# A change to a kernel

A Trainium2 kernel in raw Bass. Each change is traced through the code before it is run; then its result is given, and at the end why.

## The inputs

From the reference program:

~~~python
D_MODEL = 1024
BATCH = 1
SEQ = 256
DEPTH = 2
CHUNK = 64
NORM_EPS = 1e-6
A_HEAD_DIM = 64
A_WIDTH = D_MODEL // 2
A_HEADS = A_WIDTH // A_HEAD_DIM
A_DECAY_LORA = 64
A_ICLR_LORA = 64
A_VRES_LORA = 32
A_GATE_LORA = 128
A_GN_EPS = 64e-5
B_HEAD_DIM = 128
B_WIDTH = D_MODEL // 2
B_HEADS = B_WIDTH // B_HEAD_DIM
B_CONV = 4
EVEN_IN = 3 * A_WIDTH + 4 * B_WIDTH + 2 * B_HEADS
MIX_WIDTH = A_WIDTH + B_WIDTH
C_HEAD_DIM = 64
C_HEADS = D_MODEL // C_HEAD_DIM
C_WIDTH = C_HEADS * C_HEAD_DIM
C_WINDOW_CHUNKS = 8
C_MAX_REL = 256
D_FF = 4 * D_MODEL
PLE_DIM = 256
N_EVEN = (DEPTH + 1) // 2
N_ODD = DEPTH // 2
GRID_W = 64
CTX_LEN = 256
HEAD_DIM = 64
Q_BLOCK = 128
ROPE_THETA = 10000.0
EPS = 1e-6
MIX_HALF = D_MODEL // 2
NA_HEADS = MIX_HALF // HEAD_DIM
NA_WIN_R = 8
NA_WIN_C = 16
DA_VDIM = 2 * HEAD_DIM
DA_HEADS = MIX_HALF // DA_VDIM
GQA_Q_HEADS = MIX_HALF // HEAD_DIM
GQA_KV_HEADS = GQA_Q_HEADS // 4
HY_WIDTH = MIX_HALF
HY_EMB_DIM = 33
HY_FILTER_ORDER = 64
def setup_inputs(seed=0):
    out = dict(first_inputs(seed))
    for name, value in second_inputs(seed + 1).items():
        if name != "x":
            out[name + "_2"] = value
    return out
def setup_inputs(seed=0):
    import zlib
    import numpy as np
    out = dict(_drawn_inputs(seed))
    spreads = {}
    factors = {'rwkv_w1': 5.432,
     'rwkv_w2': 5.354,
     'rwkv_k_k': 3.618,
     'rwkv_ln_g': 2.963,
     'rwkv_ln_b': 6.437,
     'gdn_norm_g': 2.847,
     'attn_q_g': 8.0,
     'attn_k_g': 8.0,
     'ffn_conv_b_2': 8.0,
     'na_q_gain_2': 8.0,
     'na_k_gain_2': 8.0,
     'na_rpb_2': 200.0,
     'da_q_gain_2': 8.0,
     'da_k_gain_2': 8.0,
     'da_lambda_q1_2': 8.0,
     'da_lambda_k1_2': 6.979,
     'da_lambda_q2_2': 8.0,
     'da_lambda_k2_2': 8.0,
     'da_subln_gain_2': 6.721,
     'gqa_q_gain_2': 8.0,
     'gqa_k_gain_2': 8.0,
     'hy_conv_b_2': 5.446,
     'hy_freq_2': 8.0}
    for name, (base, spread) in spreads.items():
        noise = np.random.default_rng([zlib.crc32(name.encode()), seed]).standard_normal(out[name].shape)
        drawn = base * np.exp(spread * noise) if base else spread * noise
        out[name] = jnp.asarray(drawn.astype(out[name].dtype))
    for name, factor in factors.items():
        out[name] = (out[name] * factor).astype(out[name].dtype)
    return out
~~~

## The kernel

This version passes the check below. Parts that the changes do not touch are left out, as marked.

~~~python
from contextlib import ExitStack
import math
import numpy as np
import concourse.bass as bass
from concourse import mybir
ACT = mybir.ActivationFunctionType
ALU = mybir.AluOpType
AX = mybir.AxisListType
F32 = mybir.dt.float32
P = 128
D = 1024
KT = D // P
SEQ = 256
CH = 64
# ... lines 15 to 80 left out
    tt = np.arange(n)[:, None].astype(np.float64)
# ... lines 82 to 116 left out
def slot_plan(names):
    spare = range(names.index(ADA[0]), names.index(ADA[-1]) + 1)
    users, slots, before = {}, [], []
    for i in range(len(names)):
        allowed = list(range(RING)) + ([RING] if i in spare else [])
        s = min(allowed, key=lambda s: (users.get(s, [-1])[-1], -s if s == RING else s))
# ... lines 123 to 128 left out
    at, out = 0, {}
# ... lines 130 to 139 left out
    at, out = 0, {}
# ... lines 141 to 154 left out
class Steps:
# ... lines 156 to 158 left out
    def one(self):
        self.n += self.by
        return self.by
    def wait_ge(self, sem, n):
        key = str(sem)
        if n > self.seen.get(key, 0):
            self.eng.wait_ge(sem, n)
            self.seen[key] = n
    def mark(self, *names):
        for name in names:
            self.marks[name] = (self.done, self.n)
def build(nc, T, out, counts):
    with ExitStack() as ctx:
        def sb(name, shape):
            return ctx.enter_context(nc.sbuf_tensor(name, shape, F32))
        def sem(name):
            return ctx.enter_context(nc.semaphore(name))
        tensor_done, scalar_done, vector_done = sem("tensor_done"), sem("scalar_done"), sem("vector_done")
# ... lines 177 to 181 left out
        for k, v in counts.items():
            if k != "unknown" and k != "banks":
                marks[k] = (sems[v[0]], v[1])
        banks = counts.setdefault("banks", {})
# ... lines 186 to 200 left out
        PS = [ctx.enter_context(nc.psum_tensor(f"bank{i}", [P, 512], F32)) for i in range(8)]
# ... lines 202 to 227 left out
        WAT = {name: i for i, (name, _) in enumerate(PLAN)}
        SLOTS, BEFORE = slot_plan([name for name, _ in PLAN])
        SUMMED = {name for name, _ in PLAN if name.startswith(("down", "up", "cdown")) or name in ("wout0", "wout1", "qkv0", "qkv1", "qkv2", "qkv3","win3", "win4", "win0", "win1") or name.startswith("cup") and not name.endswith(".0")}
        def at(name):
            if name not in marks:
                unknown.add(name)
                return 0
            return marks[name][1]
# ... lines 236 to 239 left out
        def open_bank(name, b=None):
# ... lines 241 to 246 left out
            if state["last"][b]:
                reader, n = marks.get("read " + state["last"][b], (scalar_done, 0))
                pe.wait_ge(reader, n)
            state["last"][b] = name
            banks[name] = b
            return PS[b]
        def full(e, name):
            e.wait_ge(tensor_done, at(name))
            return PS[banks.get(name, 0)]
# ... lines 256 to 352 left out
        def pe_seven(label, chunks, lhs, SA, TB, ready, bank=None, between={}):
            pss, ws = {}, {}
            k0 = [sum(kt for _, kt in chunks[:n]) for n in range(len(chunks))]
            for n, j in seven_order(chunks):
# ... lines 357 to 362 left out
                w0, w1 = ws[n, 0], ws.get((n, 1))
# ... lines 364 to 420 left out
        def act_seven(label, U):
            copy_out(act, f"{label} m1", U)
# ... lines 423 to 455 left out
        def pe_seven_rows(label, names, groups, S, T, act_of, n, seq=None, between={}):
# ... lines 457 to 464 left out
            for q, j in seq:
# ... lines 466 to 485 left out
                for i, m in enumerate(ms):
# ... lines 487 to 530 left out
        def act_seven_copy(label, q, j, dst):
            act.wait_ge(tensor_done, at(f"{label} p{q}.{j}"))
            activation(dst, PS[banks.get(f"{label} {'x' if j == 1 else 'z'}{q}", 0)][:, :], ACT.Copy).then_inc(scalar_done, act.one())
            act.mark(f"{label} m{j} out{q}")
        def dve_seven_q(label, q, M5):
            dve.wait_ge(scalar_done, at(f"{label} m5 out{q}"))
            dve.wait_ge(tensor_done, at(f"{label} p{q}.7"))
            tt(M5, M5, PS[banks.get(f"{label} w{q}", 0)][:, :], ALU.add).then_inc(vector_done, dve.one())
# ... lines 539 to 547 left out
        def dve_seven_gated(label, U, E, tiles, gate, ready):
# ... lines 549 to 551 left out
            def place(d, t, h):
                c = slice(h * 512, (h + 1) * 512)
# ... lines 554 to 586 left out
        def pe_turn(label, srcs, b=None):
            ps = open_bank(label, b)
            for i, s in enumerate(srcs):
# ... lines 590 to 592 left out
        def copy_out(e, label, dst, src=None):
            ps = full(e, label)
            s = ps[:, :] if src is None else src(ps)
            if e is act:
                nc.scalar.activation(dst, s, ACT.Copy).then_inc(e.done, e.one())
            else:
                nc.vector.tensor_copy(dst, s).then_inc(e.done, e.one())
            e.mark("read " + label)
# ... lines 601 to 604 left out
        tt = nc.vector.tensor_tensor
# ... lines 606 to 643 left out
        def pe_pairs(label, steps, PB, between={}):
            n = len(steps)
            for i in range(n + 3):
                if i < n:
# ... lines 648 to 650 left out
                    for pair in zip(*u["scores"]):
                        for s, (a, b, q, k) in enumerate(pair):
                            last[s] = mm(ps[s][:, a:b], q, k, True, not u["table"])
                    for pair in zip(*u["table"]):
                        for s, (a, b, table) in enumerate(pair):
# ... lines 656 to 661 left out
                if 2 <= i < n + 2:
                    j = i - 2
                    u = steps[j]
                    for s in range(1 if u["lam"] else 2):
                        pe.wait_ge(vector_done, at(f"{label} p{j}.{s}"))
                        ps = open_bank(f"{label} pt{j}.{s}", u["turn_bank"][s])
                        for c, a in enumerate(u["turn"]):
# ... lines 669 to 685 left out
        def act_pairs(label, steps, PB, between={}):
            n = len(steps)
            for i in range(n + 3):
                if i < n:
# ... lines 690 to 693 left out
                    for s in range(2):
                        ps = full(act, f"{label} s{i}.{s}")
                        act.wait_ge(vector_done, at(f"{label} max{i}.{s}"))
                        for p, (a, b) in enumerate(u["parts"]):
# ... lines 698 to 706 left out
                if 2 <= i < n + 2:
# ... lines 708 to 711 left out
                    copy_out(act, f"{label} pt{j}.0", u["pt"][0], u["view"])
                    act.mark(f"{label} pt out{j}.0")
                if i >= 3 and steps[i - 3]["pv"] and not steps[i - 3]["lam"]:
                    u = steps[i - 3]
                    copy_out(act, f"{label} o{i - 3}", u["out"], lambda ps: ps[:, 0:u["out"].shape[-1]])
                if i >= 3 and steps[i - 3]["lam"]:
                    u, st = steps[i - 3], pair_stats(i - 3)
                    ps = full(act, f"{label} o{i - 3}")
                    for p, (o, col) in enumerate(u["out"]):
                        activation(o, ps[:, p * P:(p + 1) * P], ACT.Copy, scale=st[:, 8 + p:9 + p]).then_inc(scalar_done, act.one())
                    act.mark(f"read {label} o{i - 3}")
        def dve_pairs(label, steps, PB, lam=None, sums=None, junk=None, between={}):
            n = len(steps)
            for i in range(n + 4):
                if i < n:
                    u, st = steps[i], pair_stats(i)
                    np_ = len(u["parts"])
                    for s in range(2):
                        ps = full(dve, f"{label} s{i}.{s}")
                        if u["added"]:
                            if i >= 3:
                                dve.wait_ge(tensor_done, at(f"{label} turned{i - 3}"))
                            for p, ((a, b), table) in enumerate(zip(u["parts"], u["added"][s])):
# ... lines 735 to 743 left out
                if 1 <= i < n + 1:
# ... lines 745 to 750 left out
                    if u["lam"]:
                        stt(st[:, 12:12 + np_], st[:, 4:4 + np_], lam, st[:, 8 + np_:8 + 2 * np_], ALU.mult, ALU.mult).then_inc(vector_done, dve.one())
                        dve.wait_ge(vector_done, dve.n)
                        for p, (a, b) in enumerate(u["parts"]):
# ... lines 755 to 757 left out
                    else:
                        for s in range(2):
                            for p, (a, b) in enumerate(u["parts"]):
# ... lines 761 to 763 left out
                if 2 <= i < n + 2 and not steps[i - 2]["lam"]:
# ... lines 765 to 768 left out
                    copy_out(dve, f"{label} pt{j}.1", u["pt"][1], u["view"])
# ... lines 770 to 772 left out
                if i >= 4 and steps[i - 4]["lam"]:
# ... lines 774 to 776 left out
                    for p, (o, col) in enumerate(u["out"]):
# ... lines 778 to 780 left out
        R, KF, VF, AV, KK, WI, WN, TMP = (ar.take(4, SEQ) for _ in range(8))
        YA, GA, YB = (ar.take(2, 512) for _ in range(3))
        base1 = ar.at
        VT, AT_, BT, KTM = (ar.take(2, 512) for _ in range(4))
        WK = ar.take(10, 1024)
# ... lines 786 to 792 left out
        def own(ap, n=16):
            return ap[:, 0:n * CH].rearrange("p (a c) -> p a c", c=CH)
        WKF = flat(WK)
        MRB, MRK, LT1, XI1, XT1 = (own(WK[:, j]) for j in range(5))
        spare_slot = WKF[:, 6144:10240]
        HALF = [slice(CH * i, CH * i + CH) for i in range(2)]
# ... lines 799 to 804 left out
        VN1 = YA.rearrange("p t c -> p (t c)").rearrange("p (g c) -> p g c", g=4)
        LVT = flat(WN).rearrange("p (t c) -> p t c", t=2)
        LAK = MRK
        MASKED1 = [own(flat(T1[:, g]), 8) for g in range(2)]
        LX1 = [own(flat(T1[:, 2 + g]), 8) for g in range(2)]
# ... lines 810 to 821 left out
        DT, EG, QK, LT2 = own(flat(KF), 8), w8(VF), own(flat(AV), 8), own(flat(KK), 8)
        GW, BW, BB = w8(YB), own(flat(KK), 8), own(flat(YB), 8)
        SQ8 = w8(AV)
        KTQ = HT[:, 4:8, SEQ:2 * SEQ]
        XI2, XT2 = own(WK[:, 5, 0:512], 8), own(WK[:, 5, 512:1024], 8)
        MASKED2, LX2 = [own(flat(T1[:, 2]), 8)], [own(flat(T1[:, 4]), 8)]
        KBP, KD = w8(WN), w8(AT_)
        QD, WT = (WK[:, j].rearrange("p (a c) -> p a c", a=8) for j in (4, 1))
        UB = flat(KF).rearrange("p (t c) -> p t c", t=2)
# ... lines 831 to 841 left out
        def heads_of(ap, half):
            return ap.rearrange("p (g h c) -> p h g c", h=2, c=64)[:, half]
        def pe_lx(label, k, g, masked, XI):
# ... lines 845 to 848 left out
            for n in range(8):
                for r in HALF:
# ... lines 851 to 853 left out
        def pe_xlx(label, k, g, lx, XT):
# ... lines 855 to 858 left out
            if k < 5:
                ps = open_bank(lab + " XLX")
                for n in range(8):
                    for r in HALF:
# ... lines 863 to 867 left out
            for n in range(8):
                for r in HALF:
# ... lines 870 to 872 left out
        def act_lx(label, k, g, lx):
            copy_out(act, f"{label} {k}.{g} LX", lx[g], lambda ps: own(ps, 8))
        def dve_inverse_first(label, g, LT, XT, XI):
            s = slice(8 * g, 8 * g + 8)
# ... lines 877 to 888 left out
        def dve_grow(label, k, g, XI, XT):
            n, M_ = (f"{label} {k}.{g} XLX", XI) if k < 5 else (f"{label} {k}.{g} XLXt", XT)
            ps = full(dve, n)
            tt(M_[:, 8 * g:8 * g + 8, :], M_[:, 8 * g:8 * g + 8, :], own(ps, 8), ALU.add).then_inc(vector_done, dve.one())
# ... lines 893 to 898 left out
        def pe_ada(q):
            if q == 0:
                open_bank("ada")
                state["held"] = banks["ada"]
            ps = PS[banks["ada"]]
# ... lines 904 to 960 left out
        def pe_lora_up():
            pe.wait_ge(scalar_done, at("lora hid"))
            w = weight("lora_out")[:, 0:1536].rearrange("p (k c) -> p k c", k=3)
            for h in range(2):
                ps = [open_bank(f"lora up{i}.{h}") for i in range(2)]
                for j in range(2):
                    m = 2 * h + j
                    for i in range(2):
                        r = slice(64 * i, 64 * i + 64)
# ... lines 970 to 983 left out
        def pe_scores(n, a, b):
            ps = [open_bank(f"{n}{h}") for h in range(2)]
            for t in range(2):
                for g in range(4):
                    for h, i in ((0, 0), (1, 1), (0, 1), (1, 0)):
                        c, to = slice(t * P + CH * i, t * P + CH * i + CH), slice((4 * t + g) * CH, (4 * t + g + 1) * CH)
                        last = mm(ps[h][HALF[i], to], a[HALF[h], g, c], b[HALF[h], g, c], True, True)
# ... lines 991 to 1030 left out
        def pe_logits_turned():
            pe.wait_ge(scalar_done, at("read ab wide"))
            ps = open_bank("ab")
            for i, pick in enumerate((K("ada_sum")[:, 0:8], K("pair_pick"))):
# ... lines 1035 to 1047 left out
        def pe_bnorm_spread():
            pe.wait_ge(vector_done, at("bqk inv"))
            ps = [open_bank(f"bqk wide{c}") for c in range(4)]
            for c in range(4):
                r = slice(32 * c, 32 * c + 32)
# ... lines 1053 to 1055 left out
        def pe_decay():
# ... lines 1057 to 1067 left out
            for n in range(8):
                for r in HALF:
# ... lines 1070 to 1072 left out
        def pe_bscores():
# ... lines 1074 to 1078 left out
            for n, o in (("kkb", 4), ("qkb", 0)):
                ps = open_bank(n)
                for t in range(2):
                    for h in range(4):
                        for i in range(2):
                            c, to = slice(t * P + CH * i, t * P + CH * i + CH), slice((4 * t + h) * CH, (4 * t + h + 1) * CH)
                            last = mm(ps[HALF[i], to], cv(4 + h)[:, c], cv(o + h)[:, c], True, True)
                last.then_inc(tensor_done, pe.one())
                pe.mark(n)
        def pe_chunk_in(c):
            rb, cols = 64 * (c % 2), slice(c * 64, c * 64 + 64)
            pe.wait_ge(vector_done, at(f"state{c - 1}"))
            ps = [open_bank(f"sa{c}.{half}") for half in range(2)]
            for g in range(4):
                for j, Q in enumerate((APT, R)):
                    for half in range(2):
                        r = slice(64 * half, 64 * half + 64)
                        last = mm(ps[half][rb:rb + 64, j * 256 + g * 64:j * 256 + g * 64 + 64], Q[r, g, cols],
                                  ST[r, g * 64:g * 64 + 64], True, True)
            last.then_inc(tensor_done, pe.one())
            pe.mark(f"sa{c}.0", f"sa{c}.1")
        def pe_chunk_out(c):
            t, rb = c // 2, 64 * (c % 2)
            pe.wait_ge(vector_done, at(f"sa out{c}"))
            if c < 3:
                ps = open_bank(f"ds{c}")
                for hd in range(8):
                    g, r = hd // 2, 64 * (hd % 2)
                    o = ps[r:r + 64, g * 64:g * 64 + 64]
                    mm(o, BT[rb:rb + 64, t, hd * 64:hd * 64 + 64], SAs[rb:rb + 64, hd * 64:hd * 64 + 64], True, False)
                    last = mm(o, KTM[rb:rb + 64, t, hd * 64:hd * 64 + 64], VT[rb:rb + 64, t, hd * 64:hd * 64 + 64], False, True)
                last.then_inc(tensor_done, pe.one())
                pe.mark(f"ds{c}")
            ps = open_bank(f"y{c}")
            for hd in range(8):
                o = ps[rb:rb + 64, hd * 64:hd * 64 + 64]
                n = slot8(t, hd)
                mm(o, MRB[rb:rb + 64, n, :], SAs[rb:rb + 64, hd * 64:hd * 64 + 64], True, False)
                last = mm(o, MRK[rb:rb + 64, n, :], VT[rb:rb + 64, t, hd * 64:hd * 64 + 64], False, True)
            last.then_inc(tensor_done, pe.one())
            pe.mark(f"y{c}")
# ... lines 1120 to 1125 stand in the diff
            last.then_inc(tensor_done, pe.one())
            pe.mark(f"vn{c}")
            state["ob"] = open_bank(f"ob{c}")
            for h in range(4):
                mm(state["ob"][r, h * P:(h + 1) * P], QD[:, t * 4 + h, r], SB_[:, h, :], h == 0, False)
        def pe_bchunk_out(c):
            t, r = c // 2, slice(64 * (c % 2), 64 * (c % 2) + 64)
            pe.wait_ge(vector_done, at(f"vn out{c}"))
            if c < 3:
                ps = open_bank(f"dsb{c}")
                for h in range(4):
                    last = mm(ps[:, h * P:(h + 1) * P], KD[r, t * 4 + h, :], VNb[r, h * P:(h + 1) * P], True, True)
                last.then_inc(tensor_done, pe.one())
                pe.mark(f"dsb{c}")
            ps = state["ob"] if c > 0 else open_bank(f"ob{c}")
            for h in range(4):
                last = mm(ps[r, h * P:(h + 1) * P], QK[r, t * 4 + h, :], VNb[r, h * P:(h + 1) * P], c == 0, True)
            last.then_inc(tensor_done, pe.one())
            pe.mark(f"ob{c}")
        def pe_mix():
            pe_feature_block("rkv1", "raw k")
            w = weight("lora_in")[:, 0:2048].rearrange("p (k c) -> p k c", k=KT)
            pe.wait_ge(vector_done, at("lora mixed1"))
            ps = open_bank("lora")
            for k in range(KT):
                for i in range(2):
                    r = slice(64 * i, 64 * i + 64)
                    last = mm(ps[r, 0:SEQ], w[:, k, r], MIXED[i][:, k, :], k == 0, k == KT - 1)
            last.then_inc(tensor_done, pe.one())
            pe.mark("lora wa")
            pe.wait_ge(vector_done, at("lora mixed2"))
            for k in range(KT):
                last = mm(ps[:, SEQ:512], w[:, k, P:SEQ], MIXED[2][:, k, :], k == 0, k == KT - 1)
# ... lines 1159 to 1164 left out
            def spread_keys():
                pe.wait_ge(vector_done, at("kk inv"))
                ps = [open_bank(f"kk wide{g}") for g in range(4)]
                for g in range(4):
                    r = slice(32 * g, 32 * g + 32)
# ... lines 1170 to 1184 left out
            def own_values():
                pe.wait_ge(vector_done, at("lak ready"))
                pe.wait_ge(scalar_done, at("vt out"))
                for t in range(2):
                    ps = open_bank(f"lv{t}")
                    for hd in range(8):
                        for r in HALF:
# ... lines 1192 to 1224 left out
            for t in range(2):
                ps = open_bank(f"u{t}")
                for hd in range(8):
                    for r in HALF:
# ... lines 1229 to 1232 left out
            for t in range(2):
                for g in range(4):
                    for h, i in ((0, 0), (1, 1), (1, 0), (0, 1)):
                        hd, to = 2 * g + h, slice((4 * t + g) * CH, (4 * t + g + 1) * CH)
                        last = mm(ps[i][HALF[h], to], AT_[HALF[i], t, hd * 64:hd * 64 + 64], XT1[HALF[i], slot8(t, hd), :], True, True)
# ... lines 1238 to 1256 left out
            for t in range(2):
                ps = open_bank(f"ub{t}")
                for h in range(4):
                    for r in HALF:
                        last = mm(ps[r, h * P:(h + 1) * P], XT2[r, t * 4 + h, :], CVV[r, (4 * t + h) * P:(4 * t + h + 1) * P], True, True)
                last.then_inc(tensor_done, pe.one())
                pe.mark(f"ub{t}")
            ps = [open_bank(f"wb{i}") for i in range(2)]
            for n in range(8):
                for i, r in enumerate(HALF):
                    last = mm(ps[i][:, n * CH:(n + 1) * CH], KBP[r, n, :], XT2[r, n, :], True, True)
            last.then_inc(tensor_done, pe.one())
            pe.mark("wb0", "wb1")
# ... lines 1270 to 1287 left out
        def act_mix():
# ... lines 1289 to 1313 left out
            for t in range(2):
                copy_out(act, f"gate a{t}", GA[:, t, :])
# ... lines 1316 to 1328 left out
            for h in range(2):
                copy_out(act, f"lt{h}", LT1[:, 8 * h:8 * h + 8, :], lambda ps: own(ps, 8))
            act.mark("lt out")
            for n, dst in (("at", AT_), ("bt", BT), ("kt", KTM), ("vt", VT)):
                for t in range(2):
                    copy_out(act, f"{n}{t}", dst[:, t, :])
                act.mark(n + " out")
            act_bq(0)
            for k in range(1, 6):
# ... lines 1338 to 1343 left out
                if k == 2:
                    for t in range(2):
                        copy_out(act, f"lv{t}", LVT[:, t, :])
                    act.mark("lv out")
                if k == 3:
                    copy_out(act, "ab wide", ABW)
# ... lines 1350 to 1356 left out
                    activation(CVQK, CVQK, ACT.Silu).then_inc(scalar_done, act.one())
                    act.wait_ge(scalar_done, act.n)
                    activation(SQ2, CVQK, ACT.Square).then_inc(scalar_done, act.one())
                    act.mark("bqk sq")
                if k == 4:
                    for t in range(2):
                        ps = full(act, f"gate b.{t}")
                        activation(GB[:, t, :], ps[:, :], ACT.Silu).then_inc(scalar_done, act.one())
                        act.mark(f"read gate b.{t}")
                    act.wait_ge(vector_done, at("conv5"))
                    activation(CVV, CVV, ACT.Silu).then_inc(scalar_done, act.one())
                    act.mark("v silu")
                    ps = full(act, "bqk ss")
                    activation(INVG, ps[:, :], ACT.Sqrt, bias=K("eps")).then_inc(scalar_done, act.one())
                    act.mark("read bqk ss", "bqk root")
                    act.wait_ge(vector_done, at("z"))
                    activation(ALr, ALr, ACT.Exp).then_inc(scalar_done, act.one())
                    activation(ZN, ZN, ACT.Exp).then_inc(scalar_done, act.one())
                    act.wait_ge(scalar_done, act.n)
                    activation(ZN, ZN, ACT.Ln, bias=K("one")).then_inc(scalar_done, act.one())
                    act.mark("softplus")
            copy_out(act, "betab", BB, lambda ps: own(ps, 8))
            act.wait_ge(vector_done, at("gcb in"))
            activation(DT, DT, ACT.Exp).then_inc(scalar_done, act.one())
            act.mark("decay")
            for t in range(2):
                activation(EG[:, 4 * t:4 * t + 4, :], k4(PS[banks.get(f"gcb{t}", 0)][:, :]), ACT.Exp).then_inc(scalar_done, act.one())
                act.mark(f"read gcb{t}")
            activation(BEG, GC, ACT.Exp).then_inc(scalar_done, act.one())
            act.mark("gcb exp")
            act.wait_ge(tensor_done, at("qkb"))
            for t in range(2):
                copy_out(act, f"kb{t}", KTQ[:, 2 * t:2 * t + 2, :], lambda ps: two(ps[:, :]))
# ... lines 1390 to 1400 stand in the diff
            for j in range(2):
                m = 2 * h + j
                stt(dst[:, m, 1:SEQ], ps[:, j * SEQ:(j + 1) * SEQ - 1], C("mu_proj", 4 * i + m), dst[:, m, 1:SEQ],
                    ALU.mult, ALU.add).then_inc(vector_done, dve.one())
            dve.mark(f"read raw {n}.{h}")
        def dve_conv(j):
            dve.wait_ge(scalar_done, at(f"bq kept{j}"))
            ps = PS[banks.get(f"bq.{j}", 0)]
            for s in (1, 2, 3):
                for i in range(2):
                    m = 2 * j + i
                    stt(cv(m)[:, s:SEQ], ps[:, i * SEQ:(i + 1) * SEQ - s], C("conv", 12 * (3 - s) + m), cv(m)[:, s:SEQ],
                        ALU.mult, ALU.add).then_inc(vector_done, dve.one())
                dve.wait_ge(vector_done, dve.n)
            dve.mark(f"read bq.{j}", f"conv{j}")
        def dve_mask(n, dst, mask):
            for h in range(2):
                ps = full(dve, f"{n}{h}")
                tt(dst[:, 8 * h:8 * h + 8, :], own(ps, 8), rows(K(mask), 8), ALU.mult).then_inc(vector_done, dve.one())
                dve.mark(f"read {n}{h}")
        def dve_chunk_in(c):
            t, r = c // 2, slice(64 * (c % 2), 64 * (c % 2) + 64)
            if c == 0:
                nc.vector.tensor_copy(SAs[r, :], PU[r, t, :]).then_inc(vector_done, dve.one())
            else:
                for half in range(2):
                    ps = full(dve, f"sa{c}.{half}")
                    tt(heads_of(SAs[r, :], half), ps[r, 0:256].rearrange("p (g c) -> p g c", g=4),
                       heads_of(PU[r, t, :], half), ALU.add).then_inc(vector_done, dve.one())
            dve.mark(f"sa out{c}")
        def dve_chunk_out(c):
            t, r = c // 2, slice(64 * (c % 2), 64 * (c % 2) + 64)
            if c < 3:
                ps = full(dve, f"ds{c}")
                wl = bc(WI[:, :, c * 64 + 63], [P, 4, 64])
                S3 = ST.rearrange("p (g c) -> p g c", g=4)
                p3 = ps[:, 0:256].rearrange("p (g c) -> p g c", g=4)
                if c == 0:
                    tt(S3, p3, wl, ALU.mult).then_inc(vector_done, dve.one())
                else:
                    tt(S3, S3, p3, ALU.add).then_inc(vector_done, dve.one())
# ... lines 1442 to 1455 stand in the diff
            nc.vector.tensor_reduce(SM[:, 32:48], Y16, AX.X, ALU.add).then_inc(vector_done, dve.one())
            dve.wait_ge(vector_done, dve.n)
            ts(SM[:, 32:48], SM[:, 32:48], 1.0 / 64, None, ALU.mult).then_inc(vector_done, dve.one())
            dve.wait_ge(vector_done, dve.n)
            tt(Y16, Y16, bc(SM[:, 32:48], [P, 16, 64]), ALU.subtract).then_inc(vector_done, dve.one())
            dve.wait_ge(vector_done, dve.n)
        def dve_y_var():
            tt(Q16, Y16, Y16, ALU.mult).then_inc(vector_done, dve.one())
            dve.wait_ge(vector_done, dve.n)
            nc.vector.tensor_reduce(SM[:, 32:48], Q16, AX.X, ALU.add).then_inc(vector_done, dve.one())
            dve.wait_ge(vector_done, dve.n)
            dve.mark("y var")
        def dve_y_scale():
            dve.wait_ge(scalar_done, at("y root"))
            nc.vector.reciprocal(SM[:, 48:64], SM[:, 48:64]).then_inc(vector_done, dve.one())
            dve.wait_ge(vector_done, dve.n)
            tt(Y16, Y16, bc(SM[:, 48:64], [P, 16, 64]), ALU.mult).then_inc(vector_done, dve.one())
            tt(Q16, VT.rearrange("p t (h c) -> p (t h) c", h=8), bc(BON, [P, 16, 64]), ALU.mult).then_inc(vector_done, dve.one())
            dve.wait_ge(vector_done, dve.n)
        def dve_y_affine():
            dve.wait_ge(loaded["mix_rows"], at("mix rows"))
            y4 = YA.rearrange("p t (a c) -> p t a c", a=2)
            tt(y4, y4, LNG.unsqueeze(1).broadcast_to([P, 2, 2, SEQ]), ALU.mult).then_inc(vector_done, dve.one())
            dve.wait_ge(vector_done, dve.n)
            tt(y4, y4, LNB.unsqueeze(1).broadcast_to([P, 2, 2, SEQ]), ALU.add).then_inc(vector_done, dve.one())
        def dve_y_out():
            dve.wait_ge(vector_done, dve.n)
            tt(YA, YA, SQ1, ALU.add).then_inc(vector_done, dve.one())
            dve.wait_ge(vector_done, dve.n)
            tt(YA, YA, GA, ALU.mult).then_inc(vector_done, dve.one())
            dve.mark("ya src")
        def dve_bchunk_in(c):
            t, r = c // 2, slice(64 * (c % 2), 64 * (c % 2) + 64)
            if c == 0:
                nc.vector.tensor_copy(VNb[r, :], UB[r, t, :]).then_inc(vector_done, dve.one())
            else:
                ps = full(dve, f"vn{c}")
                tt(VNb[r, :], UB[r, t, :], ps[r, :], ALU.subtract).then_inc(vector_done, dve.one())
                dve.mark(f"read vn{c}")
            dve.mark(f"vn out{c}")
        def dve_bchunk_out(c):
            t, rb = c // 2, 64 * (c % 2)
            r = slice(rb, rb + 64)
            if c < 3:
                ps = full(dve, f"dsb{c}")
                dve.wait_ge(vector_done, dve.n)
                if c == 0:
                    nc.vector.tensor_copy(SB_, k4(ps[:, :])).then_inc(vector_done, dve.one())
                else:
                    for h in range(4):
# ... lines 1506 to 1512 stand in the diff
            ts(SHIFT[:, :, 0:1], HT[:, :, 0:1], -1.0, None, ALU.mult).then_inc(vector_done, dve.one())
            dve.wait_ge(vector_done, dve.n)
            for i in range(3):
                for k in range(KT):
                    stt(MIXED[i][:, k, :], SHIFT[:, k, :], C("mu_lora", 8 * i + k), HT[:, k, 0:SEQ], ALU.mult, ALU.add).then_inc(vector_done, dve.one())
                dve.mark(f"lora mixed{i}")
            for h in range(2):
                dve_mixed("k", 1, KF, h)
            dve.wait_ge(vector_done, dve.n)
            for g in range(4):
                ts(VN1[:, g, :], KF[:, g, :], C("k_k", g), None, ALU.mult).then_inc(vector_done, dve.one())
            dve.mark("vn")
            dve_mixed("r", 0, R, 0)
            dve.wait_ge(scalar_done, at("lora sig0"))
            dve.wait_ge(loaded["const"], at("const in"))
            for g in range(4):
                nc.vector.tensor_tensor_scan(WI[:, g, :], K("carry"), TMP[:, g, :], 0.0, ALU.mult, ALU.add).then_inc(vector_done, dve.one())
            dve.wait_ge(vector_done, dve.n)
            tt(KK, WI, TMP, ALU.subtract).then_inc(vector_done, dve.one())
            dve.wait_ge(vector_done, dve.n)
            dve.mark("cw")
            dve.wait_ge(scalar_done, at("kk root"))
            nc.vector.reciprocal(INVK, INVK).then_inc(vector_done, dve.one())
            dve.mark("kk inv")
            dve.wait_ge(scalar_done, at("lora sig1"))
            for g in range(4):
                ts(TMP[:, g, :], AV[:, g, :], 1.0, C("k_a", g), ALU.subtract, ALU.mult).then_inc(vector_done, dve.one())
            dve.wait_ge(vector_done, dve.n)
            stt(KF, TMP, 1.0, KF, ALU.add, ALU.mult).then_inc(vector_done, dve.one())
            dve_mixed("r", 0, R, 1)
            for g in range(4):
                ps = full(dve, f"kk wide{g}")
                tt(VN1[:, g, :], VN1[:, g, :], ps[:, 0:SEQ], ALU.mult).then_inc(vector_done, dve.one())
# ... lines 1546 to 1612 left out
            for t in range(2):
                copy_out(dve, f"u{t}", PU[:, t, :])
            for i in range(2):
                copy_out(dve, f"apt{i}", APT.rearrange("p g (t i c) -> p i t g c", t=2, i=2)[:, i],
                         lambda ps: ps[:, :].rearrange("p (t g c) -> p t g c", t=2, g=4))
            dve.wait_ge(vector_done, dve.n)
            dve_chunk_in(0)
            copy_out(dve, "gc", GC, lambda ps: ps[:, 0:8])
            dve.wait_ge(vector_done, dve.n)
            for t in range(2):
                ps = k4(full(dve, f"gcb{t}")[:, :])
                for r in HALF:
                    tt(DT[r, 4 * t:4 * t + 4, :], ps[r, :, r], bc(GC[r, 4 * t:4 * t + 4], [CH, 4, CH]), ALU.subtract).then_inc(vector_done, dve.one())
            dve.wait_ge(vector_done, dve.n)
            ts(DT, DT, 0.0, None, ALU.min).then_inc(vector_done, dve.one())
            dve.mark("gcb in")
            dve.wait_ge(scalar_done, at("decay"))
            stt(LT2, own(full(dve, "kkb"), 8), -1.0, DT, ALU.mult, ALU.mult).then_inc(vector_done, dve.one())
            dve.mark("read kkb")
            dve.wait_ge(vector_done, dve.n)
            tt(LT2, LT2, BB, ALU.mult).then_inc(vector_done, dve.one())
            dve.wait_ge(vector_done, dve.n)
            dve_inverse_first("gdn", 0, LT2, XT2, XI2)
            tt(QK, own(full(dve, "qkb"), 8), DT, ALU.mult).then_inc(vector_done, dve.one())
            dve.mark("read qkb")
            dve_masked("gdn", 1, 0, MASKED2, LT2)
            dve_chunk_out(0)
            dve.wait_ge(scalar_done, at("gcb exp"))
            tt(BEG, BEG, BETA, ALU.mult).then_inc(vector_done, dve.one())
            nc.vector.tensor_copy(KDS, DT[:, :, CH - 1]).then_inc(vector_done, dve.one())
            k8, v8 = KTQ.rearrange("p k (a c) -> p k a c", a=2), CVV.rearrange("p (a c) -> p a c", a=8)
            def wide(ap):
                return ap.rearrange("p (k a) -> p k a", a=2).unsqueeze(3).broadcast_to([P, 4, 2, P])
            def k42(ap):
                return ap.rearrange("p (k a) c -> p k a c", a=2)
            for k in range(1, 6):
                if k < 5:
                    dve_masked("gdn", k + 1, 0, MASKED2, LT2)
                if k < 4:
                    dve.wait_ge(vector_done, dve.n)
                    dve_chunk_in(k)
                dve_grow("gdn", k, 0, XI2, XT2)
                if k < 5:
                    dve_flip("gdn", k, 0, XI2, XT2)
                else:
                    dve.mark("gdn ready")
                if k < 4:
                    dve_chunk_out(k)
                if k == 1:
                    tt(QK, QK, rows(K("own_upto"), 8), ALU.mult).then_inc(vector_done, dve.one())
                elif k == 2:
                    dve.wait_ge(scalar_done, at("kv out"))
                    tt(v8, v8, bc(BETA, [P, 8, P]), ALU.mult).then_inc(vector_done, dve.one())
                    tt(k42(KBP), k8, wide(BEG), ALU.mult).then_inc(vector_done, dve.one())
                elif k == 3:
                    tt(k42(KD), k8, wide(KDS), ALU.mult).then_inc(vector_done, dve.one())
# ... lines 1669 to 1681 stand in the diff
                    dve_y_affine()
                if c == 2:
                    dve_y_out()
                if c == 3:
                    dve_ada_rows()
                dve_bchunk_out(c)
                if c == 0:
# ... lines 1689 to 1694 stand in the diff
            dve.mark("ob sq")
            dve.wait_ge(scalar_done, at("ob root"))
            nc.vector.reciprocal(INV2, INV2).then_inc(vector_done, dve.one())
            dve.wait_ge(vector_done, dve.n)
            tt(y, y, bc(INV2, [P, 8, P]), ALU.mult).then_inc(vector_done, dve.one())
            dve.wait_ge(vector_done, dve.n)
            tt(y, y, rows(NG, 8), ALU.mult).then_inc(vector_done, dve.one())
            dve.wait_ge(vector_done, dve.n)
            tt(YB, YB, GB, ALU.mult).then_inc(vector_done, dve.one())
            dve.mark("yb src")
            dve_mod()
        def pe_norm_sum(label, tiles):
            pe.wait_ge(scalar_done, at(label + " sq"))
            ps = open_bank(f"{label} ss")
            for q, a, src in tiles:
                last = mm(ps[32 * q:32 * q + 32, a:a + src.shape[-1]], K("head_pick32"), src, True, True)
            last.then_inc(tensor_done, pe.one())
            pe.mark(f"{label} ss")
        def act_norm_root(label, inv):
            ps = full(act, f"{label} ss")
            activation(inv, ps[:, :], ACT.Sqrt, bias=K("eps"), scale=1.0 / 64).then_inc(scalar_done, act.one())
            act.mark(f"read {label} ss", f"{label} root")
        def dve_norm_inverse(label, inv):
            dve.wait_ge(scalar_done, at(f"{label} root"))
            nc.vector.reciprocal(inv, inv).then_inc(vector_done, dve.one())
            dve.mark(f"{label} inv")
        def pe_norm_spread(label, inv):
            pe.wait_ge(vector_done, at(f"{label} inv"))
            ps = [open_bank(f"{label} wide{c}") for c in range(4)]
            for c in range(4):
                r = slice(32 * c, 32 * c + 32)
                last = mm(ps[c][:, :], K("head_sel")[r, :], inv[r, :], True, True)
            last.then_inc(tensor_done, pe.one())
            pe.mark(*[f"{label} wide{c}" for c in range(4)])
# ... lines 1729 to 1735 left out
        def pe_rotate(label, tiles):
            for b in range(0, len(tiles), 2):
                ps = open_bank(f"rot {label}{b // 2}")
                for j, q in enumerate(tiles[b:b + 2]):
# ... lines 1740 to 1804 left out
        def act_eout():
            for h in range(2):
                if h == 1:
                    act.wait_ge(vector_done, at("ob sq"))
                    activation(INV2, INV2, ACT.Sqrt, bias=K("eps"), scale=1.0 / P).then_inc(scalar_done, act.one())
                    act.mark("ob root")
# ... lines 1811 to 1819 left out
        def pe_eout():
            ws, pss = [], {}
            for h, (Y, src) in enumerate(((YA, "ya src"), (YB, "yb src"))):
# ... lines 1823 to 1904 left out
        def act_mlp(i):
# ... lines 1906 to 1929 left out
            for t in range(2):
                for h in range(2):
                    copy_out(act, f"pproj{i}.{t}.{h}", M["PP"][:, t, h * 512:(h + 1) * 512])
# ... lines 1933 to 1950 left out
        def dve_mlp(i):
# ... lines 1952 to 1965 left out
            dve_row_sums(f"up{i}.0", 0, up_pair(i, 0), slice(0, 512), US, (5,))
# ... lines 1967 to 1970 left out
            dve_row_sums(f"up{i}.0", 0, up_pair(i, 0), slice(0, 512), US, (7,))
            dve_token_sums(f"up{i}", HT[:, :, 0:P], HT[:, :, P:SEQ], UT, (1, 3))
            dve_row_sums(f"up{i}.0", 0, up_pair(i, 0), slice(0, 512), US, (6, 3))
            for p in range(4):
# ... lines 1975 to 1979 left out
                if p < 3:
                    dve_row_sums(f"up{i}.{p + 1}", 0, up_pair(i, p + 1), slice(0, 512), US, (5, 7), prev=l)
# ... lines 1982 to 1984 left out
                if p < 3:
                    dve_row_sums(f"up{i}.{p + 1}", 0, up_pair(i, p + 1), slice(0, 512), US, (6, 3), prev=l)
# ... lines 1987 to 1997 left out
            for n, (names, kt) in enumerate(down_chunks(i)):
# ... lines 1999 to 2014 left out
        def dve_embed(i, t, halves=(0, 1)):
            for h in halves:
                dve.wait_ge(scalar_done, at(f"sg{i}.{h}.{t}"))
                c = slice(h * 512, (h + 1) * 512)
# ... lines 2019 to 2037 left out
        for g in range(8):
# ... lines 2039 to 2042 left out
            for s in range(2):
                r = slice(64 * s, 64 * s + 64)
# ... lines 2045 to 2093 left out
        def act_attn():
# ... lines 2095 to 2110 left out
            for t in range(2):
                copy_out(act, f"v0.{t}", VB[:, t, 0:512])
            copy_out(act, "v1.0", VB[:, 0, 512:1024])
            def last_values():
                copy_out(act, "v1.1", VB[:, 1, 512:1024])
                act.mark("v out")
            act_pairs("band", band_steps, PB3, {1: last_values})
        def dve_attn():
# ... lines 2119 to 2131 left out
            dve_row_sums("q pair", 0, pairs[0], slice(0, 512), QKS, (5,))
# ... lines 2133 to 2136 left out
            dve_row_sums("q pair", 0, pairs[0], slice(0, 512), QKS, (7,))
            dve_token_sums("qk", HT[:, :, 0:P], HT[:, :, P:SEQ], QKT, (1, 3))
            dve_row_sums("q pair", 0, pairs[0], slice(0, 512), QKS, (6, 3))
            def normed(i, n, Q):
                dve_norm_apply(n, lambda c, ps: [(Q.rearrange("p (a b) c -> p b a c", b=4)[:, c], two(ps[:, :]), C("attn_" + n[0]))])
            for n, Q in (("q", QB), ("k", KB)):
# ... lines 2143 to 2150 left out
                if n == "q":
                    dve_row_sums("k pair", 0, pairs[1], slice(0, 512), QKS, (5, 7), prev=l)
# ... lines 2153 to 2155 left out
                if n == "q":
                    dve_row_sums("k pair", 0, pairs[1], slice(0, 512), QKS, (6, 3), prev=l)
# ... lines 2158 to 2219 left out
        def cup_block(i, half, t):
            if i == 0:
                return F["GV"][:, 4 * half + 2 * t:4 * half + 2 * t + 2, 1:1 + SEQ]
            return F["GV"][:, 4 * half:4 * half + 4, 1 + t * P:1 + (t + 1) * P]
# ... lines 2224 to 2295 left out
        def act_ffn(i, S):
# ... lines 2297 to 2319 left out
            for p in range(5):
                l = f"cup{i} {p}"
                for q in range(len(cup_groups[i])):
# ... lines 2323 to 2334 left out
                    todo = [(m, j) for j, m in enumerate(cup_outputs(i, p, q))]
# ... lines 2336 to 2346 left out
        def dve_ffn(i, S):
            def half(t):
# ... lines 2349 to 2359 left out
            for n in ("u0", "m5", "u1", "m6", "t0", "m3", "t1", "u2", "m4", "u3", "t2", "t3") if S == 2 else ("h0", "x0", "u0", "h1", "t0", "x1", "u1", "t1"):
                {"h": half, "x": ready, "u": unit, "t": turned, "m": lambda j: dve_wout(1, j)}[n[0]](int(n[1]))
# ... lines 2362 to 2379 left out
            def sums(g, which):
                if g < len(groups()):
                    p, q = groups()[g]
                    ms = cup_groups[i][q]
                    dve_row_sums(f"cup{i} {p}", q, cup_pair(i, p), slice(ms[0] * P, ms[-1] * P + P), cup_sums(i), which,
# ... lines 2385 to 2396 left out
            for g, (p, q) in enumerate(groups()):
# ... lines 2398 to 2408 left out
                ms = list(enumerate(cup_outputs(i, p, q)))
# ... lines 2410 to 2417 left out
            for s in range(S):
                l = f"cdown{i}.{s}"
                for n, (names, kt) in enumerate(cdown_chunks(i, s)):
# ... lines 2421 to 2460 left out
        def act_wout_m5(s):
            act.wait_ge(tensor_done, at(f"wout{s} m5"))
            activation(OM[s], PS[banks.get(f"wout z{s}", 0)][:, :], ACT.Copy).then_inc(scalar_done, act.one())
# ... lines 2464 to 2488 left out
        def dve_wout_gated(d, src, t, h):
            c = slice(h * 512, (h + 1) * 512)
# ... lines 2491 to 2494 left out
        def dve_wout(s, j):
# ... lines 2496 to 2499 left out
            if j == 2:
                dve.wait_ge(tensor_done, at(f"wout{s} m2"))
                dve_wout_gated(junk512, PS[banks.get(f"wout x{s}", 0)][:, :], 2 * s, 0)
                dve.mark(f"read wout x{s}")
            elif j == 5:
                dve.wait_ge(scalar_done, at(f"wout m5 out{s}"))
                dve.wait_ge(tensor_done, at(f"wout{s} m7"))
                add(M5, M5, PS[banks.get(f"wout w{s}", 0)][:, :])
                dve.mark(f"wout m7 used{s}")
            elif j == 6:
                dve.wait_ge(scalar_done, at(f"wout m1 out{s}"))
                dve.wait_ge(tensor_done, at(f"wout{s} m6"))
                add(U, U, PS[banks.get(f"wout y{s}", 0)][:, :])
# ... lines 2513 to 2515 left out
            elif j == 3:
                dve.wait_ge(tensor_done, at(f"wout{s} m3"))
                add(junk512, U, PS[banks.get(f"wout z{s}", 0)][:, :])
# ... lines 2519 to 2522 left out
            else:
                dve.wait_ge(tensor_done, at(f"wout{s} m4"))
                add(U, U, PS[banks.get(f"wout w{s}", 0)][:, :])
# ... lines 2526 to 2530 left out
        for g in range(4):
            pt = PTN[g % 2]
            for c in range(3):
# ... lines 2534 to 2537 left out
                for s in range(2):
                    r = slice(64 * s, 64 * s + 64)
# ... lines 2540 to 2553 left out
        for g in range(4):
            for c in range(3):
# ... lines 2556 to 2560 left out
                for s in range(2):
                    r = slice(64 * s, 64 * s + 64)
# ... lines 2563 to 2681 left out
        def act_even():
# ... lines 2683 to 2715 left out
            copy_out(act, "vn.0", VN[:, 0, :])
            act.wait_ge(vector_done, at("win 1 joined1"))
            for t in range(1, 4):
                copy_out(act, f"vn.{t}", VN[:, t, :])
# ... lines 2720 to 2727 left out
            for t in range(4):
                copy_out(act, f"vd.{t}", VD5[:, t, :])
# ... lines 2730 to 2736 left out
            for s in range(2):
                act.wait_ge(tensor_done, at(f"wout{s} m1"))
                activation(OU[s], PS[banks.get(f"wout x{s}", 0)][:, :], ACT.Copy).then_inc(scalar_done, act.one())
# ... lines 2740 to 2746 left out
        def dve_even():
            def normed(n, Q, gain):
                dve_norm_apply(n + "5", lambda c, ps: [(Q[:, c, :], ps[:, :], C(gain))])
            def sums(g, which):
                if g < 4:
                    p, q = g // 2, g % 2
                    dve_row_sums(f"win {p}", q, w_pairs[p], slice(q * SEQ, (q + 1) * SEQ), EWS, which, prev="win 0" if p else None)
            def join(g):
                p, q = g // 2, g % 2
                l, Q, N = f"win {p}", QN if p else QD5, KN if p else KD5
                M1, mt = EWM1[q], slice(2 * q, 2 * q + 2)
# ... lines 2758 to 2865 left out
        def pe_odd():
# ... lines 2867 to 2886 left out
            def spectrum(label, even, odd, blocks):
                for j, (c, m) in enumerate(blocks):
# ... lines 2889 to 2967 left out
        def act_odd():
# ... lines 2969 to 2992 left out
            copy_out(act, "gv", VG.rearrange("p a b -> p (a b)"))
            for t in range(2):
                copy_out(act, f"z turned{t}", ZTM[:, t, :])
# ... lines 2996 to 3012 left out
        def dve_odd():
# ... lines 3014 to 3101 left out
            def long(q):
# ... lines 3103 to 3108 left out
                s = slice(2 * q, 2 * q + 2)
# ... lines 3110 to 3118 left out
        def _(sp):
# ... lines 3120 to 3129 left out
            for i, (name, cols) in enumerate(PLAN):
# ... lines 3131 to 3257 left out
def lay_out(a):
# ... lines 3259 to 3265 left out
    def cols(prefix, w, at=0, skip=0):
# ... lines 3267 to 3309 left out
    for i, (name, n) in enumerate(plan):
# ... lines 3311 to 3335 left out
    for name, (at, n) in CPLAN.items():
# ... lines 3337 to 3364 left out
~~~

## The check

Each version is built for the chip and then run in the instruction-level simulator with its race detector on. The run must end, and the outputs must be finite and agree with the reference within bounds. A version can fail by a data race, a semaphore race, a deadlock, NaN or inf, wrong values, a read of memory that it has not written, or a refusal by the build. The simulator fills memory that was never written with NaN and refuses most reads of bytes that still belong to an earlier tile. The race detector takes semaphore waits and drains, with what follows from them, as order. Queue order serves between TensorE's matmuls and transposes, except in the row-tile case below; on another engine it does not order a compute instruction's write after an earlier compute instruction's read, whatever the distance. It also counts as data races, when nothing orders them, two engines on one PSUM bank and 32-partition quadrant, reads included; two matmuls from different row tiles of one tiling mode into one bank and quadrant; and two Pool instructions in which different Q7 cores both read or both write the same 16 partitions, the cores being counted from each operand's start partition. A wait on an engine's compute instruction covers its earlier compute instructions. Most reads of SBUF or PSUM bytes last written under another tensor's name are refused, padding included.

## Change 1, to the kernel above

~~~diff
--- before.py
+++ after.py
@@ -1120,6 +1120,8 @@
         def pe_bchunk_in(c):
             t, r = c // 2, slice(64 * (c % 2), 64 * (c % 2) + 64)
             pe.wait_ge(vector_done, at(f"bstate{c - 1}"))
+            if c == 1:
+                pe.wait_ge(scalar_done, at("read wb1"))
             ps = open_bank(f"vn{c}")
             for h in range(4):
                 last = mm(ps[r, h * P:(h + 1) * P], WT[:, t * 4 + h, r], SB_[:, h, :], True, True)
@@ -1390,11 +1392,19 @@
             for t in range(2):
                 copy_out(act, f"vb{t}", CVV[:, t * 512:(t + 1) * 512])
             act.mark("kv out")
+            copy_out(act, "y0", YA[0:64, 0, :], lambda ps: ps[0:64, :])
             for k in range(1, 6):
                 act_lx("gdn", k, 0, LX2)
+            for t in range(2):
+                copy_out(act, f"ub{t}", UB[:, t, :])
+            for i, r in enumerate(HALF):
+                copy_out(act, f"wb{i}", WT[:, :, r], lambda ps: own(ps, 8))
             act.wait_ge(vector_done, at("y var"))
             activation(SM[:, 48:64], SM[:, 32:48], ACT.Sqrt, bias=K("gn_eps"), scale=1.0 / 64).then_inc(scalar_done, act.one())
             act.mark("y root")
+            for c in range(4):
+                r = slice(64 * (c % 2), 64 * (c % 2) + 64)
+                copy_out(act, f"ob{c}", YB[r, c // 2, :], lambda ps: ps[r, :])
         def dve_mixed(n, i, dst, h):
             dve.wait_ge(scalar_done, at(f"kept {n}.{h}"))
             ps = PS[banks.get(f"raw {n}.{h}", 0)]
@@ -1442,14 +1452,14 @@
                     dve.wait_ge(vector_done, dve.n)
                     tt(S3, S3, wl, ALU.mult).then_inc(vector_done, dve.one())
                 dve.mark(f"read ds{c}", f"state{c}")
-            copy_out(dve, f"y{c}", YA[r, t, :], lambda ps: ps[r, :])
             if c > 0:
-                dve.wait_ge(vector_done, dve.n)
+                own_y = full(dve, f"y{c}")
                 for half in range(2):
-                    ps = full(dve, f"sa{c}.{half}")
-                    y_ = heads_of(YA[r, t, :], half)
-                    tt(y_, y_, ps[r, 256:512].rearrange("p (g c) -> p g c", g=4), ALU.add).then_inc(vector_done, dve.one())
+                    ps = PS[banks.get(f"sa{c}.{half}", 0)]
+                    tt(heads_of(YA[r, t, :], half), heads_of(own_y[r, :], half), ps[r, 256:512].rearrange("p (g c) -> p g c", g=4),
+                       ALU.add).then_inc(vector_done, dve.one())
                     dve.mark(f"read sa{c}.{half}")
+                dve.mark(f"read y{c}")
         Y16, Q16 = YA.rearrange("p t (h c) -> p (t h) c", h=8), SQ1.rearrange("p t (h c) -> p (t h) c", h=8)
         def dve_y_centre():
             dve.wait_ge(vector_done, dve.n)
@@ -1506,7 +1516,6 @@
                         stt(SB_[:, h, :], SB_[:, h, :], EG[:, 4 * t + h, rb + 63:rb + 64], ps[:, h * P:(h + 1) * P],
                             ALU.mult, ALU.add).then_inc(vector_done, dve.one())
                 dve.mark(f"read dsb{c}", f"bstate{c}")
-            copy_out(dve, f"ob{c}", YB[r, t, :], lambda ps: ps[r, :])
         def dve_mix():
             dve.wait_ge(vector_done, dve.n)
             tt(SHIFT[:, :, 1:SEQ], HT[:, :, 0:SEQ - 1], HT[:, :, 1:SEQ], ALU.subtract).then_inc(vector_done, dve.one())
@@ -1669,13 +1678,10 @@
                     for t in range(2):
                         tt(QD[:, 4 * t:4 * t + 4, :], CVQK[:, 0:4, t * P:(t + 1) * P], EG[:, 4 * t:4 * t + 4, :], ALU.mult).then_inc(vector_done, dve.one())
                 elif k == 4:
+                    dve.wait_ge(scalar_done, at("read y0"))
                     dve_y_centre()
-                    dve_y_var()
-            for t in range(2):
-                copy_out(dve, f"ub{t}", UB[:, t, :])
-            for i, r in enumerate(HALF):
-                copy_out(dve, f"wb{i}", WT[:, :, r], lambda ps: own(ps, 8))
-            dve.wait_ge(vector_done, dve.n)
+            dve_y_var()
+            dve.wait_ge(scalar_done, at("read ub1"))
             for c in range(4):
                 dve_bchunk_in(c)
                 if c == 1:
@@ -1689,6 +1695,7 @@
                     dve_y_scale()
                 dve.wait_ge(vector_done, dve.n)
             y = YB.rearrange("p t (h c) -> p (t h) c", h=4)
+            dve.wait_ge(scalar_done, at("read ob3"))
             tt(SQ8, y, y, ALU.mult).then_inc(vector_done, dve.one())
             dve.wait_ge(vector_done, dve.n)
             nc.vector.tensor_reduce(INV2, SQ8, AX.X, ALU.add).then_inc(vector_done, dve.one())
~~~

### Trace

1. The diff, hunk by hunk.
- `pe_bchunk_in`: for c == 1, TensorE gains a wait on `scalar_done` for "read wb1".
- `act_mix`: ScalarE gains the copies of y0 (to `YA[0:64, 0]`), ub0/ub1 (to `UB`), wb0/wb1 (to `WT`) and ob0..3 (to `YB`).
- `dve_chunk_out`: the copy of y{c} is gone. For c > 0 one `tt` reads `own_y` and the sa{c} bank and writes YA, and the "read y{c}" mark follows.
- `dve_bchunk_out`: the ob copy is gone.
- `dve_mix`: a wait on "read y0" precedes `dve_y_centre`, `dve_y_var` moves after the k loop, and the ub/wb copies with their `dve.n` wait become a wait on "read ub1". A wait on "read ob3" precedes the `SQ8` square.

2. Is WT complete before TensorE reads it? `vn1` reads `WT[:, t * 4 + h, r]`. ScalarE writes both halves in `copy_out(act, f"wb{i}", WT[:, :, r], ...)`, and "read wb1" is the count after the second. A wait on it also covers wb0. For c = 2 and 3 the same queue has already passed the wait. For c = 0, `ob0` is opened in `pe_bchunk_out`, which reads QK and VNb and not WT. Complete.

3. What did WT hold earlier? `QD, WT` take WK rows 4 and 1, and row 1 is `MRK`, read by the y matmuls. ScalarE writes WT only after `full(act, "wb0")`. DVE reads YA3 data inside k = 3, before "gdn ready" at k = 5, and XT2 for wb is final only then. The TensorE wait for "gdn ready" stands in lines left out, but the wb operands need it. The old MRK reads are then behind the wb completion, as far as the printed lines show.

4. UB is `flat(KF)`, whose first 512 columns are DT. DVE's reads of DT are `QK = qkb * DT` and the `KDS` copy, both before the k loop. ub0 needs XT2 from k = 5, so ScalarE's write follows those reads through TensorE. DVE's reading side is `tensor_copy(VNb[r, :], UB[r, t, :])` for c = 0, guarded by `dve.wait_ge(scalar_done, at("read ub1"))`; later c use both t values, and ub1 is the second copy. This one holds.

5. Does the lost `dve.n` wait matter? `dve_y_var` ends with `dve.wait_ge(vector_done, dve.n)`, so every earlier DVE instruction is complete before `dve_bchunk_in(0)` writes VNb. The Q16 write in `dve_y_var` starts from Y16, settled by the last wait of `dve_y_centre`. SQ1 was already written while XT2 was live, and again by `dve_y_scale` while WT was live, so the move brings no new overlap.

6. YA for y0: ScalarE writes partitions 0..63 of t = 0 after tensor y0. `VN1` also lies on YA, and its DVE users come before "sa out0", which `pe_chunk_out(0)` waits for. DVE writes other cells: c = 1 takes partitions 64..127 of t = 0, c = 2 and 3 take t = 1. `dve_y_centre` reads all of YA after the waits on "read y0" and on its own count. Ordered.

7. YB for ob: BB overlaps YB. `tt(LT2, LT2, BB, ...)` runs before k = 1, and ob0 waits for "vn out0", later on DVE. ob1 is opened in `pe_bchunk_in(1)`, completes after "vn out1", and ScalarE copies it in order 0, 1, 2, 3. The square of `y` waits for "read ob3". Banks are reopened through `marks.get("read " + ...)`, and `copy_out` on ScalarE supplies that mark.

8. Can the engines wait in a circle? ScalarE's last block runs lx 1..5, ub, wb, wait "y var", root, ob0..3. DVE reaches "y var" without needing ub or wb, then waits for ub1, which ScalarE gives before its "y var" wait. `dve_y_scale` waits for "y root", ahead of the ob copies. TensorE's vn1 waits for wb1, also ahead of them. No circle there. The y0 copy sits before `act_lx("gdn", 1, ...)`: whether TensorE issues y0 before its first gdn product that needs LX, and whether the kb/vb turns come before a reopening of y0's bank, stands in lines left out. No finding rests on it.

9. Next, the combined add, with c = 1: t = 0, r = 64..127. `own_y = full(dve, "y1")` returns a PSUM bank, and `ps = PS[banks.get("sa1.0", 0)]` is another PSUM bank. The instruction is
`tt(heads_of(YA[r, t, :], half), heads_of(own_y[r, :], half), ps[r, 256:512].rearrange(...), ALU.add)`.
Shapes: `heads_of` gives [64, 4, 64] and the second input is [64, 4, 64]; they agree. Waiting for y1 covers sa1, which TensorE issued earlier and DVE already waited for in `dve_chunk_in(1)`.

10. Are the operands legal for VectorE? Both tensor inputs are in PSUM. The Trainium skill's page "PSUM — Partial Sum Buffer" says a VectorE instruction may take at most one tensor input from PSUM; with two, trn2 reads the second as zeros and reports no error. The removed code kept to this: it copied y to YA in SBUF, waited, then added the sa part with one PSUM input. `tt` is plain `nc.vector.tensor_tensor`, so nothing stages one input in SBUF.

11. Following the result: the second input is `ps[r, 256:512]`, the product R·ST, the carried state's share of chunk c's output. Read as zeros, it leaves YA[r, t] = y{c} alone for c = 1 (t 0, rows 64..127), c = 2 (t 1, rows 0..63) and c = 3 (t 1, rows 64..127). Chunk 0 has no such share and is right. Three quarters of the tokens lose the state term before group normalisation, so the mean, variance and output of those rows change. All values remain finite.

12. Weighing. Orders for UB, WT, YB and YA close on printed waits. The order of y0 against LX on TensorE is unseen and counts for little. The double PSUM input is certain, on every schedule, six instructions in all. The cited rule speaks of zeros and no error, which points to wrong values rather than a refusal; a builder check on the operands would turn it into a build refusal. The forecast is finite outputs that disagree with the reference.

Verdict before the run: it gives wrong values (chance of passing: 10 in 100).

### Result

The version was refused by the build.

~~~text
AssertionError: tensor_tensor: in0 and in1 cannot both be in PSUM; an instruction reads at most one non-scalar input from PSUM (copy one to SBUF first)
  line 3251, in build: @block.vector
  line 3258, in _: f()
  line 1669, in dve_mix: dve_chunk_out(k)
  line 1459, in dve_chunk_out: tt(heads_of(YA[r, t, :], half), heads_of(own_y[r, :], half), ps[r, 256:512].rearrange("p (g c) -> p g c", g=4),
~~~

## Trying a fix

Step 10 found this fault. The message's in0 is `heads_of(own_y[r, :], half)` and its in1 is `ps[r, 256:512]`, both banks, at line 1459 for each c above 0. Line 1669 calls it. One input must reach SBUF first; YA's own cells can hold y.

~~~diff
--- before.py
+++ after.py
@@ -1454,11 +1454,11 @@
                 dve.mark(f"read ds{c}", f"state{c}")
             if c > 0:
-                own_y = full(dve, f"y{c}")
+                copy_out(dve, f"y{c}", YA[r, t, :], lambda ps: ps[r, :])
+                dve.wait_ge(vector_done, dve.n)
                 for half in range(2):
                     ps = PS[banks.get(f"sa{c}.{half}", 0)]
-                    tt(heads_of(YA[r, t, :], half), heads_of(own_y[r, :], half), ps[r, 256:512].rearrange("p (g c) -> p g c", g=4),
-                       ALU.add).then_inc(vector_done, dve.one())
+                    y_ = heads_of(YA[r, t, :], half)
+                    tt(y_, y_, ps[r, 256:512].rearrange("p (g c) -> p g c", g=4), ALU.add).then_inc(vector_done, dve.one())
                     dve.mark(f"read sa{c}.{half}")
-                dve.mark(f"read y{c}")
         Y16, Q16 = YA.rearrange("p t (h c) -> p (t h) c", h=8), SQ1.rearrange("p t (h c) -> p (t h) c", h=8)
         def dve_y_centre():
~~~

Each add now reads one bank and YA in SBUF, after a wait on the copy. Chunk 0 stays with ScalarE, as do ub, wb and ob. The wait for y{c} still covers sa{c}. The remaining risk is a deadlock hidden by the refusal: ScalarE copies y0 before the gdn LX copies, while TensorE's order there and the bank choice stand in left-out lines. The printed orders all close, so passing is more likely than not. Chance of passing: 72 in 100.

The patched version passed the check.

The run confirms the one-bank add and shows that no deadlock followed; the patched version was not run on a chip. The patch cures the fault. It gives up the merged add: VectorE again copies y1 to y3, waits, then adds. ScalarE keeps the y0, ub, wb and ob copies, none tested alone. "The printed orders all close" is false: the link from "gdn ready" to the UB and WT copies runs through left-out TensorE lines.

## Why change 1 failed

The deciding rule is in the message and agrees with the Trainium skill's page "PSUM — Partial Sum Buffer": a VectorE instruction takes at most one tensor input from PSUM, pointer scalars aside. Before the change these lines kept to it. The y part was first copied to `YA` in SBUF, and the sa bank was then added in place, with a wait between the two.

On a chip. The build refuses this version, so no program exists and nothing reaches a chip.

The trace in hindsight. Steps 9 and 10 found the exact instruction and the exact rule. Step 12 then chose the wrong outcome: "points to wrong values rather than a refusal". It took the page's "report no error" as a statement about the builder as well, though it names a builder check as the alternative. Before the run, nothing printed showed the builder's assertion. What was printed is that both operands are plainly `psum_tensor` banks when the kernel is traced, and that the check lists a refusal by the build among the ways to fail. That left refusal at least as open as wrong values. Step 11 follows values that no run produced.

Step 3 has a false line, "DVE reads YA3 data inside k = 3". In that trip DVE waits for y3 through `full(dve, f"y{c}")` and writes YA. That wait puts the last `MRK` reads before "gdn ready". The link from there to the UB and WT copies must be a TensorE wait for "gdn ready" in lines left out, so the printed code does not show it. Step 12 therefore goes too far in saying that the orders for UB and WT "close on printed waits".

Step 4's list of the DVE reads of DT is also short: the `ts` with `ALU.min` and the `stt` that writes LT2 read it too, both before the k loop, so its conclusion is unchanged.

The order of y0 against the LX copies, which step 8 left open, brought no deadlock in the patched version.

To carry over. When a change merges a PSUM-to-SBUF copy with the add that follows it, name the memory of each tensor input of the new VectorE instruction; at most one may be in PSUM, pointer scalars aside. A `tensor_tensor` whose two inputs are both visibly in PSUM while the kernel is built should be forecast as a build refusal.
